# Attention pipeline rework: PE issue order of scores and values, per-map logits signalling between VectorE and ScalarE, VectorE step order

A Trainium2 kernel in raw Bass, reviewed for correctness before it was run.

## The reference

~~~python
import math
import jax
import jax.numpy as jnp
from jax import lax
import numpy as np
D_MODEL = 1024
BATCH = 1
SEQ = 1024
DEPTH = 2
CHUNK = 64
HEAD_DIM = 64
A_Q_HEADS = 6
A_KV_HEADS = 2
A_GROUP = A_Q_HEADS // A_KV_HEADS
WINDOW = 128
A_PREV_CHUNKS = WINDOW // CHUNK - 1
A_BAND = (A_PREV_CHUNKS + 1) * CHUNK
B_HEADS = 6
B_QK_DIM = 32
B_V_DIM = 2 * B_QK_DIM
Q_BLOCK = 128
POOL_WINDOWS = (2, 4, 8, 16)
C_GROUPS = len(POOL_WINDOWS)
C_GROUP_DIM = 64
A_WIDTH = A_Q_HEADS * HEAD_DIM
B_WIDTH = B_HEADS * B_V_DIM
C_WIDTH = C_GROUPS * C_GROUP_DIM
MIX_WIDTH = A_WIDTH + B_WIDTH + C_WIDTH
IN_SPLITS = (A_Q_HEADS * HEAD_DIM, A_KV_HEADS * HEAD_DIM, A_KV_HEADS * HEAD_DIM,
             B_HEADS * 2 * B_QK_DIM, B_HEADS * 2 * B_QK_DIM, B_WIDTH, C_WIDTH)
IN_WIDTH = sum(IN_SPLITS)
IN_OFFSETS = tuple(int(v) for v in np.cumsum(IN_SPLITS)[:-1])
N_REL_BUCKETS = 32
REL_MAX_DISTANCE = 128
N_ATTN_HEADS = A_Q_HEADS + B_HEADS
D_FF = 2816
CONV_WIDTH = 3
LN_EPS = 1e-5
SUBLN_EPS = 1e-5
NEG_INF = -1e30
ALPHA = (2 * DEPTH) ** 0.25
BETA = (8 * DEPTH) ** -0.25
kernel_name = 'hybrid_chunk_causal_encoder'
def layer_norm(x, g, b):
    xf = x.astype(jnp.float32)
    mu = jnp.mean(xf, axis=-1, keepdims=True)
    var = jnp.mean(jnp.square(xf - mu), axis=-1, keepdims=True)
    y = (xf - mu) * lax.rsqrt(var + LN_EPS) * g.astype(jnp.float32) + b.astype(jnp.float32)
    return y.astype(x.dtype)
def t5_bucket(rel):
    half = N_REL_BUCKETS // 2
    max_exact = half // 2
    n = jnp.abs(rel)
    large = max_exact + (jnp.log(jnp.maximum(n, 1).astype(jnp.float32) / max_exact)
                         / math.log(REL_MAX_DISTANCE / max_exact) * (half - max_exact)).astype(jnp.int32)
    large = jnp.minimum(large, half - 1)
    return jnp.where(rel > 0, half, 0) + jnp.where(n < max_exact, n, large)
def swa_sink_attention(q, k, v, sink, bias):
    b, s = q.shape[0], q.shape[1]
    nc = s // CHUNK
    qc = q.reshape(b, nc, CHUNK, A_KV_HEADS, A_GROUP, HEAD_DIM)
    def band(t):
        tc = t.reshape(b, nc, CHUNK, A_KV_HEADS, HEAD_DIM)
        tp = jnp.pad(tc, ((0, 0), (A_PREV_CHUNKS, 0), (0, 0), (0, 0), (0, 0)))
        return jnp.concatenate([tp[:, i:i + nc] for i in range(A_PREV_CHUNKS + 1)], axis=2)
    kb, vb = band(k), band(v)
    logits = jnp.einsum('bcqkgd,bcjkd->bckgqj', qc, kb).astype(jnp.float32) * (HEAD_DIM ** -0.5)
    logits = logits + bias.astype(jnp.float32).reshape(A_KV_HEADS, A_GROUP, CHUNK, A_BAND)
    key_chunk = jnp.arange(nc)[:, None] - A_PREV_CHUNKS + jnp.arange(A_BAND)[None, :] // CHUNK
    valid = key_chunk >= 0
    logits = jnp.where(valid[None, :, None, None, None, :], logits, NEG_INF)
    sink_logit = jnp.broadcast_to(
        sink.astype(jnp.float32).reshape(A_KV_HEADS, A_GROUP)[None, None, :, :, None, None],
        logits.shape[:-1] + (1,))
    p = jax.nn.softmax(jnp.concatenate([logits, sink_logit], axis=-1), axis=-1)[..., :-1]
    o = jnp.einsum('bckgqj,bcjkd->bcqkgd', p.astype(v.dtype), vb)
    return o.reshape(b, s, A_WIDTH)
def diff_attention(q, k, v, lam, lam_init, subln_g, bias_table):
    b, s = q.shape[0], q.shape[1]
    nb = s // Q_BLOCK
    qb = jnp.moveaxis(q.reshape(b, nb, Q_BLOCK, B_HEADS, 2, B_QK_DIM), 1, 0)
    k_pos = jnp.arange(s)
    k_chunk = k_pos // CHUNK
    def block(args):
        qblk, bi = args
        q_pos = bi * Q_BLOCK + jnp.arange(Q_BLOCK)
        bias = bias_table[t5_bucket(k_pos[None, :] - q_pos[:, None])]
        logits = jnp.einsum('bqhtd,bkhtd->bhtqk', qblk, k).astype(jnp.float32) * (B_QK_DIM ** -0.5)
        logits = logits + jnp.transpose(bias, (2, 0, 1)).astype(jnp.float32)[None, :, None]
        mask = k_chunk[None, :] <= (q_pos // CHUNK)[:, None]
        p = jax.nn.softmax(jnp.where(mask, logits, NEG_INF), axis=-1)
        w = p[:, :, 0] - lam * p[:, :, 1]
        return jnp.einsum('bhqk,bkhe->bqhe', w.astype(v.dtype), v)
    o = lax.map(block, (qb, jnp.arange(nb)))
    o = jnp.moveaxis(o, 0, 1).reshape(b, s, B_HEADS, B_V_DIM)
    of = o.astype(jnp.float32)
    of = of * lax.rsqrt(jnp.mean(jnp.square(of), axis=-1, keepdims=True) + SUBLN_EPS)
    of = of * subln_g.astype(jnp.float32) * (1.0 - lam_init)
    return of.reshape(b, s, B_WIDTH).astype(v.dtype)
def multiscale_pool(xc, w_pool, scale):
    b, s = xc.shape[0], xc.shape[1]
    xg = xc.astype(jnp.float32).reshape(b, s, C_GROUPS, C_GROUP_DIM)
    cs = jnp.cumsum(xg, axis=1)
    t = jnp.arange(s) + 1
    outs = []
    for g, w in enumerate(POOL_WINDOWS):
        c = cs[:, :, g]
        lag = jnp.pad(c, ((0, 0), (w, 0), (0, 0)))[:, :s]
        cnt = jnp.minimum(t, w).astype(jnp.float32)[None, :, None]
        outs.append((c - lag) / cnt - xg[:, :, g])
    y = jnp.stack(outs, axis=2).astype(xc.dtype)
    y = jnp.einsum('bsgc,gcd->bsgd', y, w_pool)
    return y.reshape(b, s, C_WIDTH) * scale
def conv_gated_mlp(x, w_up, conv_w, conv_b, w_down):
    s = x.shape[1]
    h = x @ w_up
    hp = jnp.pad(h, ((0, 0), (CONV_WIDTH - 1, 0), (0, 0)))
    hc = conv_b + hp[:, 0:s] * conv_w[0]
    for i in range(1, CONV_WIDTH):
        hc = hc + hp[:, i:i + s] * conv_w[i]
    g, u = jnp.split(hc, 2, axis=-1)
    return (jax.nn.silu(g) * u) @ w_down
def setup_inputs(seed: int = 0) -> dict:
    key = jax.random.key(seed)
    ks = jax.random.split(key, 24)
    f32 = jnp.float32
    nrm = lambda k, shape, sc: jax.random.normal(k, shape, f32) * sc
    return {
        'x': nrm(ks[0], (BATCH, SEQ, D_MODEL), 1.0),
        'w_in': nrm(ks[1], (DEPTH, D_MODEL, IN_WIDTH), D_MODEL ** -0.5),
        'a_sink': nrm(ks[2], (DEPTH, A_Q_HEADS), 0.5),
        'lam_q1': nrm(ks[3], (DEPTH, B_QK_DIM), 0.1),
        'lam_k1': nrm(ks[4], (DEPTH, B_QK_DIM), 0.1),
        'lam_q2': nrm(ks[5], (DEPTH, B_QK_DIM), 0.1),
        'lam_k2': nrm(ks[6], (DEPTH, B_QK_DIM), 0.1),
        'b_subln_g': 1.0 + nrm(ks[7], (DEPTH, B_V_DIM), 0.02),
        'c_pool_w': nrm(ks[8], (DEPTH, C_GROUPS, C_GROUP_DIM, C_GROUP_DIM), C_GROUP_DIM ** -0.5),
        'c_scale': 1.0 + nrm(ks[9], (DEPTH, C_WIDTH), 0.1),
        'w_o': nrm(ks[10], (DEPTH, MIX_WIDTH, D_MODEL), BETA * MIX_WIDTH ** -0.5),
        'ln1_g': 1.0 + nrm(ks[11], (DEPTH, D_MODEL), 0.02),
        'ln1_b': nrm(ks[12], (DEPTH, D_MODEL), 0.02),
        'w_up': nrm(ks[13], (DEPTH, D_MODEL, 2 * D_FF), D_MODEL ** -0.5),
        'conv_w': nrm(ks[14], (DEPTH, CONV_WIDTH, 2 * D_FF), CONV_WIDTH ** -0.5),
        'conv_b': nrm(ks[15], (DEPTH, 2 * D_FF), 0.02),
        'w_down': nrm(ks[16], (DEPTH, D_FF, D_MODEL), BETA * D_FF ** -0.5),
        'ln2_g': 1.0 + nrm(ks[17], (DEPTH, D_MODEL), 0.02),
        'ln2_b': nrm(ks[18], (DEPTH, D_MODEL), 0.02),
        'rel_bias': nrm(ks[19], (N_REL_BUCKETS, N_ATTN_HEADS), 0.5),
    }
def reference(x, w_in, a_sink, lam_q1, lam_k1, lam_q2, lam_k2, b_subln_g, c_pool_w, c_scale,
              w_o, ln1_g, ln1_b, w_up, conv_w, conv_b, w_down, ln2_g, ln2_b, rel_bias):
    b, s, _ = x.shape
    f32 = jnp.float32
    qi = jnp.arange(CHUNK)[:, None]
    kj = jnp.arange(A_BAND)[None, :]
    bias_a = jnp.transpose(rel_bias[t5_bucket(kj - A_PREV_CHUNKS * CHUNK - qi)][..., :A_Q_HEADS], (2, 0, 1))
    bias_table_b = rel_bias[:, A_Q_HEADS:]
    for l in range(DEPTH):
        h = x @ w_in[l]
        aq, ak, av, bq, bk, bv, cx = jnp.split(h, IN_OFFSETS, axis=-1)
        oa = swa_sink_attention(aq.reshape(b, s, A_Q_HEADS, HEAD_DIM),
                                ak.reshape(b, s, A_KV_HEADS, HEAD_DIM),
                                av.reshape(b, s, A_KV_HEADS, HEAD_DIM), a_sink[l], bias_a)
        lam_init = 0.8 - 0.6 * math.exp(-0.3 * l)
        lam = (jnp.exp(jnp.sum(lam_q1[l].astype(f32) * lam_k1[l].astype(f32)))
               - jnp.exp(jnp.sum(lam_q2[l].astype(f32) * lam_k2[l].astype(f32))) + lam_init)
        ob = diff_attention(bq.reshape(b, s, B_HEADS, 2, B_QK_DIM),
                            bk.reshape(b, s, B_HEADS, 2, B_QK_DIM),
                            bv.reshape(b, s, B_HEADS, B_V_DIM), lam, lam_init, b_subln_g[l], bias_table_b)
        oc = multiscale_pool(cx, c_pool_w[l], c_scale[l])
        mixed = jnp.concatenate([oa, ob, oc], axis=-1) @ w_o[l]
        x = layer_norm(ALPHA * x + mixed, ln1_g[l], ln1_b[l])
        x = layer_norm(ALPHA * x + conv_gated_mlp(x, w_up[l], conv_w[l], conv_b[l], w_down[l]),
                       ln2_g[l], ln2_b[l])
    return x
_drawn_inputs = setup_inputs
def setup_inputs(seed=0):
    import zlib
    import numpy as np
    out = dict(_drawn_inputs(seed))
    spreads = {}
    factors = {'a_sink': 8.0,
     'lam_q1': 8.0,
     'lam_k1': 3.223,
     'lam_q2': 3.785,
     'lam_k2': 3.257,
     'b_subln_g': 8.0,
     'conv_b': 6.463}
    for name, (base, spread) in spreads.items():
        noise = np.random.default_rng([zlib.crc32(name.encode()), seed]).standard_normal(out[name].shape)
        drawn = base * np.exp(spread * noise) if base else spread * noise
        out[name] = jnp.asarray(drawn.astype(out[name].dtype))
    for name, factor in factors.items():
        out[name] = (out[name] * factor).astype(out[name].dtype)
    return out
~~~

## The kernel before

This version passed the check below.

Parts that the change does not touch are left out, as marked.

~~~python
import math
from contextlib import ExitStack, contextmanager
import numpy as np
import concourse.bass as bass
from concourse import mybir
F32 = mybir.dt.float32
F32R = mybir.dt.float32r
I32 = mybir.dt.int32
ALU = mybir.AluOpType
ACT = mybir.ActivationFunctionType
AX = mybir.AxisListType
P = 128
DEPTH, S, D = 2, 1024, 1024
KT = D // P
TT = S // P
HALF = 512
HD = 64
A_HEADS, B_HEADS, QK = 6, 6, 32
PAIRS = 3
A_W, KV_W, B_W, C_W = 384, 128, 384, 256
COL_AQ, COL_AK, COL_AV = 0, A_W, A_W + KV_W
COL_BQ = A_W + 2 * KV_W
COL_BK, COL_BV = COL_BQ + B_W, COL_BQ + 2 * B_W
COL_C = COL_BQ + 3 * B_W
D_FF = 2816
FT = D_FF // P
GROUPS = FT // 2
POOL_WINDOWS = (2, 4, 8, 16)
PADC = 16
NEAR = 256
REL = 384
BUCKETS, MAX_DISTANCE = 32, 128
ALPHA = (2 * DEPTH) ** 0.25
SCALE_A, SCALE_B = HD ** -0.5, QK ** -0.5
EPS = 1e-5
MASKED = -1e30
LAM_INIT = [0.8 - 0.6 * math.exp(-0.3 * l) for l in range(DEPTH)]
SLOTS = 4
TILES = 4 + 4 * PAIRS + KT + 2 * FT + FT
UNITS = 2 * TT
TAP = [0, 44, 128]
LN_G, LN_B = [88, 104], [96, 112]
CONV_B, C_SCALE, SUB_G = 172, 216, 218
SINK, NEG_SINK, NEG_LAM = 224, 230, 236
NPRM = 256
class Count:
# ... lines 47 to 51 left out
    def value(self, ahead=0):
        return self.base + (self.n + ahead) * self.step
def hold(eng, passed):
    eng.sem_inc(passed, 1)
ROOT_STEPS = 8
# ... lines 57 to 67 left out
@contextmanager
def repeat(eng, times, per):
    start = {c: (c.base, c.n) for c in per}
    with eng.Fori(0, times) as i:
# ... lines 72 to 78 left out
def encoder(nc, x, w_in, a_sink, lam_q1, lam_k1, lam_q2, lam_k2, b_subln_g, c_pool_w, c_scale, w_o,
            ln1_g, ln1_b, w_up, conv_w, conv_b, w_down, ln2_g, ln2_b, rel_bias,
            onehot, mask_a, mask_b, pool_ratio, identity, out, rep_dram, near_dram, prm_dram):
    with ExitStack() as ctx:
        def sb(name, cols, dt=F32):
            return ctx.enter_context(nc.sbuf_tensor(name, [P, cols], dt))
# ... lines 85 to 94 left out
        w_raw = w_raw_t[:, :].rearrange("p (n c) -> p n c", n=SLOTS)
        def over(name, tensor, cols):
            return nc.alloc_sbuf_tensor_at(name, [P, cols], F32R, offset=at[tensor])
        w_lo = over("w_lo", "w_raw", SLOTS * 1024)[:, :].rearrange("p (n c) -> p n c", n=SLOTS)
# ... lines 99 to 112 left out
        pool_w = k_b[:, 0:256].rearrange("p (c n) -> p c n", c=2)
        def exps(u, m):
            at = 2048 * (u % 2) + 1024 * m
            return scores[:, at:at + 1024]
# ... lines 117 to 119 left out
        pt = ctx.enter_context(nc.psum_tensor("psum", [P, 8 * HALF], F32))
# ... lines 121 to 125 left out
        turned = ps[:, 2048:3072]
        def out_bank(u):
            at = 3072 + HALF * (u % 2)
            return ps[:, at:at + HALF]
        def sem(name):
            return ctx.enter_context(nc.semaphore(name))
# ... lines 132 to 303 left out
        def _(pe):
# ... lines 305 to 308 left out
            pending = [False]
            def retire(mm):
                if pending[0]:
                    mm.then_inc(s["w_used"], 1)
                    pending[0] = False
            def take():
                pe.wait_ge(s["ring_free"], free.up())
                uses[0] += 1
                return ring(uses[0] - 1)
            def tile_in():
                pe.wait_ge(s["w_ready"], ready.up())
                slots[0] += 1
                return (slots[0] - 1) % SLOTS
            def dense(hi, lo, first=None):
                n = tile_in()
                o = take()
                for k in range(KT):
# ... lines 326 to 328 left out
                    wl = w_lo[:, n, k * P:(k + 1) * P]
                    for w, v in ((wh, hi), (wh, lo), (wl, hi)):
                        for h in range(2):
                            mm = nc.tensor.matmul(o[:, h * HALF:(h + 1) * HALF], w,
                                                  v[:, k, h * HALF:(h + 1) * HALF],
                                                  start=(k == 0 and w is wh and v is hi),
                                                  stop=(k == KT - 1 and w is wl))
                            retire(mm)
                mm.then_inc(s["ring_full"], 1)
                pending[0] = True
            def turn8(dst, src, signal):
                for k in range(8):
                    mm = nc.tensor.transpose(dst[:, k * P:(k + 1) * P], src(k), ident)
                    retire(mm)
                mm.then_inc(signal, 1)
            pe.wait_ge(s["small"], 16 * 11)
            pe.wait_ge(s["rep_ready"], 1)
            for h in range(12):
                if h >= 2:
                    pe.wait_ge(s["rep_copied"], h - 1)
                nc.tensor.matmul(out_bank(h)[:, 0:REL], bias_rep[:, h, :], oh, start=True,
                                 stop=True).then_inc(s["rep_full"], 1)
            pe.wait_ge(s["stage"], 16 * 20)
            for l in range(DEPTH):
                for g, n in ((0, 120), (1, 91)):
                    at = (l * 2 + g) * P
                    mm = nc.tensor.transpose(turned[:, at:at + n], stage[0:n, l, g, :], ident[0:n, 0:n])
            mm.then_inc(s["prm_turned"], 1)
            for t in range(TT):
                pe.wait_ge(x_landed[t], 16)
                o = take()
                turn8(o, lambda k: x_in[:, t, k * P:(k + 1) * P], s["ring_full"])
            x_ready.up(TT)
            v_cop = Count(s["v_copied"])
            weights, t_cop = Count(s["weights"]), Count(s["turned_copied"])
            o_read, m_cop = Count(s["o_read"]), Count(s["mix_copied"])
            tok_ready = Count(s["tok_ready"])
            mix_low, z_ready = Count(s["mix_low"]), Count(s["z_ready"])
            hid_low, d_free = Count(s["hid_low"]), Count(s["down_free"])
            pooled = Count(s["pooled"])
            def attention(kind):
                maps = 2 if kind == "b" else 1
                values = v_b if kind == "b" else v_a
                o_seen, m_seen = o_read.n, m_cop.n
                for step in range(UNITS + 3):
                    if step < UNITS:
                        u = step
                        t, h = divmod(u, 2)
                        for m in range(maps):
                            o = take()
                            if kind == "b":
                                r, n, lo = HD * h + QK * m, QK, 0
                                keys = k_b
                            else:
                                r, n, lo = HD * h, HD, max(0, t - 1)
                                keys = k_a
                            width = (t + 1 - lo) * P
                            for c in range(0, width, HALF):
                                e = min(c + HALF, width)
                                mm = nc.tensor.matmul(o[:, c:e], q_t[r:r + n, t * P:(t + 1) * P],
                                                      keys[r:r + n, lo * P + c:lo * P + e],
                                                      start=True, stop=True)
                            mm.then_inc(s["ring_full"], 1)
                    u = step - 2
                    if 0 <= u < UNITS:
                        t, h = divmod(u, 2)
                        lo = 0 if kind == "b" else max(0, t - 1)
                        pe.wait_ge(s["turned_copied"], t_cop.up())
                        if u >= 2:
                            pe.wait_ge(s["o_read"], o_read.base + o_seen + u - 1)
                        if u >= 3 and h == 1:
                            pe.wait_ge(s["mix_copied"], m_cop.base + m_seen + (u - 1) // 2)
                        for b in range(lo, t + 1):
                            mm = nc.tensor.matmul(out_bank(u)[:, 0:HD],
                                                  exps(u, 1)[:, (b - lo) * P:(b - lo + 1) * P],
                                                  values[:, b, HD * h:HD * (h + 1)],
                                                  start=(b == lo), stop=(b == t))
                        mm.then_inc(s["pv"], 1)
                    u = step - 1
                    if 0 <= u < UNITS:
                        t, h = divmod(u, 2)
                        lo = 0 if kind == "b" else max(0, t - 1)
                        pe.wait_ge(s["weights"], weights.up())
                        for b in range(t + 1 - lo):
                            mm = nc.tensor.transpose(turned[:, b * P:(b + 1) * P],
                                                     exps(u, 0)[:, b * P:(b + 1) * P], ident)
                            if b < t - lo:
                                retire(mm)
                        mm.then_inc(s["w_turned"], 1)
                    u = step - 3
                    if 0 <= u and u % 2 == 1:
                        if kind == "b":
                            pe.wait_ge(s["tok_ready"], tok_ready.up(2))
                        else:
                            pe.wait_ge(s["o_read"], o_read.base + o_seen + u + 1)
                        nc.tensor.transpose(out_bank(u)[:, P:2 * P], tok[:, (u // 2) % 2, :], ident)\
                            .then_inc(s["mix_turned"], 1)
                o_read.up(UNITS)
                m_cop.up(TT)
            def norm():
                for step in range(TT + 2):
                    t = step - 2
                    if t >= 0:
                        pe.wait_ge(s["z_ready"], z_ready.up())
                        o = take()
                        turn8(o, lambda k: z[:, t % 2, k * P:(k + 1) * P], s["ring_full"])
                    if step < TT:
                        turn8(down(step), lambda k: x_sum[:, k, step * P:(step + 1) * P], s["ln_full"])
                x_ready.up(TT)
            per_pair = 3 + 2 * UNITS + 1 + UNITS
            per_layer = 6 + PAIRS * per_pair + KT + 2 * FT + 2 * TT
            counts = {free: per_layer, ready: TILES, x_ready: 2 * TT,
                      v_cop: 1 + PAIRS, weights: 2 * UNITS * PAIRS,
                      t_cop: 2 * UNITS * PAIRS, o_read: 2 * UNITS * PAIRS, m_cop: 2 * TT * PAIRS, tok_ready: UNITS * PAIRS,
                      mix_low: KT, z_ready: 2 * TT, hid_low: FT, d_free: GROUPS * KT, pooled: 2}
            with repeat(pe, DEPTH, counts) as l:
                slots[0] = 0
                pe.wait_ge(s["x_split"], x_ready.value())
                dense(x_hi, x_lo)
                dense(x_hi, x_lo)
                dense(x_hi, x_lo)
                pe.wait_ge(s["ring_free"], free.value(1))
                turn8(turned, lambda k: q_t[:, k * P:(k + 1) * P], s["v_turned"])
                v_cop.up()
                dense(x_hi, x_lo)
                for c in range(2):
# ... lines 455 to 458 left out
                    for h in range(2):
# ... lines 460 to 462 left out
                        retire(mm) if h == 0 else None
                    mm.then_inc(s["ring_full"], 1)
                with repeat(pe, PAIRS, {free: per_pair, ready: 4, v_cop: 1,
                                        weights: 2 * UNITS, t_cop: 2 * UNITS, o_read: 2 * UNITS,
# ... lines 467 to 469 left out
                    dense(x_hi, x_lo)
                    pe.wait_ge(s["ring_free"], free.value(2))
                    pe.wait_ge(s["v_copied"], v_cop.value())
                    turn8(turned, lambda k: exps(1, 1)[:, k * P:(k + 1) * P], s["v_turned"])
                    pe.wait_ge(s["v_copied"], v_cop.up())
                    attention("b")
                    dense(x_hi, x_lo)
                    pe.wait_ge(s["ring_free"], free.value(2))
                    attention("a")
                slots[0] = 0
                for j in range(KT):
                    dense(x_hi, x_lo, first=mix_low if j == 0 else None)
                mix_low.up(KT)
                pe.wait_ge(s["ring_free"], free.value(2))
                norm()
                pe.wait_ge(s["x_split"], x_ready.value())
# ... lines 486 to 488 left out
                def down_group(g):
                    pe.wait_ge(s["hid_low"], hid_low.up(2))
                    a, b = tile_in(), tile_in()
                    for d in range(KT):
                        pe.wait_ge(s["down_free"], d_free.up())
                        o = down(d)
                        for j, n in ((0, a), (1, b)):
                            wh, wl = (w[:, n, d * P:(d + 1) * P] for w in (w_hi, w_lo))
                            for q, (w, v) in enumerate(((wh, 0), (wh, 1), (wl, 0))):
                                for h in range(2):
# ... lines 499 to 503 left out
                                    if d == KT - 1 and j == 0 and q == 2 and h == 1:
                                        mm.then_inc(s["w_used"], 1)
                        mm.then_inc(s["down_full"], 1)
                    pending[0] = True
                slots[0] = 0
# ... lines 509 to 524 left out
        def _(act):
# ... lines 526 to 538 left out
            for h in range(12):
                flat = rep_dram[h].rearrange("p c -> (p c)")[P:P + P * (REL - 1)]
                act.dma_start(near[:, h, :], flat.rearrange("(p c) -> p c", c=REL - 1)[:, 0:NEAR])\
                    .then_inc(s["near_landed"], 16)
            act.wait_ge(s["lam_sum"], 1)
            nc.scalar.activation(stat[:, 0:4], stat[:, 4:8], ACT.Exp).then_inc(s["lam_exp"], 1)
            act.wait_ge(s["prm_made"], 1)
            for l in range(DEPTH):
# ... lines 547 to 554 left out
            act.wait_ge(s["near_stored"], 16 * 12)
            act.dma_start(table_b[:, :, 3 * NEAR:], near_dram[0, 1].rearrange("h p c -> p h c"))\
                .then_inc(s["tables"], 16)
            v_turned, logits = Count(s["v_turned"]), Count(s["logits"])
            w_turned, m_turned = Count(s["w_turned"]), Count(s["mix_turned"])
            prm_landed, mix_copied = Count(s["prm_landed"], 16), Count(s["mix_copied"])
            full, ln_stats = Count(s["ring_full"], n=TT), Count(s["ln_stats"])
            prod = Count(s["prod"])
            def col(c):
                return prm[:, c:c + 1] if type(c) is int else prm[:, bass.ds(c, 1)]
            def attention(kind, p):
                maps = 2 if kind == "b" else 1
                scale = SCALE_B if kind == "b" else SCALE_A
                for step in range(UNITS + 3):
                    if step < UNITS:
                        u = step
                        t, h = divmod(u, 2)
                        width = (t + 1) * P if kind == "b" else min(t + 1, 2) * P
                        act.wait_ge(s["logits"], logits.up())
                        st = stat[:, 16 * (u % 2):16 * (u % 2) + 16]
                        for m in range(maps):
                            e = nc.scalar.activation(exps(u, m)[:, 0:width], exps(u, m)[:, 0:width], ACT.Exp,
                                                     bias=st[:, 2 + m:3 + m], scale=scale,
                                                     accum_out=st[:, 4 + m:5 + m])
                        if kind == "a":
                            e = nc.scalar.activation(st[:, 5:6], st[:, 3:4], ACT.Exp, bias=st[:, 2:3])
                        e.then_inc(s["probs"], 1)
                    u = step - 1
                    if 0 <= u < UNITS:
                        t = u // 2
                        width = (t + 1) * P if kind == "b" else min(t + 1, 2) * P
                        act.wait_ge(s["w_turned"], w_turned.up())
                        nc.scalar.copy(exps(u, 1)[:, 0:width], turned[:, 0:width]).then_inc(s["turned_copied"], 1)
                    u = step - 3
                    if 0 <= u and u % 2 == 1:
                        t = u // 2
                        act.wait_ge(s["mix_turned"], m_turned.up())
                        tile = p if kind == "a" else p + PAIRS
                        scale_by = 1.0 if kind == "a" else prm[:, SUB_G:SUB_G + 1]
                        dst = mix_t[:, bass.ds(tile * S + t * P, P)]
                        nc.scalar.activation(dst, out_bank(u)[:, P:2 * P], ACT.Copy, scale=scale_by)\
                            .then_inc(s["mix_copied"], 1)
                        mix_copied.up()
            def norm():
                for step in range(TT + 1):
                    if step < TT:
                        t = step
                        act.wait_ge(s["ln_stats"], ln_stats.up())
                        st = stat[:, 16 * (t % 2):16 * (t % 2) + 16]
                        nc.scalar.activation(z[:, t % 2, :], down(t), ACT.Identity, bias=st[:, 15:16],
                                             scale=st[:, 14:15]).then_inc(s["z_ready"], 1)
                    if step >= 1:
                        x_parts(step - 1)
            counts = {v_turned: 1 + PAIRS, logits: 2 * UNITS * PAIRS, w_turned: 2 * UNITS * PAIRS,
                      m_turned: 2 * TT * PAIRS, prm_landed: 1, mix_copied: 2 * TT * PAIRS,
                      xt: 2 * TT, ln_stats: 2 * TT, prod: FT,
                      full: 6 + PAIRS * (4 + 3 * UNITS) + KT + 2 * FT + 2 * TT}
            with repeat(act, DEPTH, counts) as l:
                act.wait_ge(s["prm_landed"], prm_landed.up())
                act.wait_ge(s["v_turned"], v_turned.up())
                nc.scalar.copy(v_a, turned.rearrange("p (t c) -> p t c", t=TT)).then_inc(s["v_copied"], 1)
                full.up(6)
                with repeat(act, PAIRS, {v_turned: 1, logits: 2 * UNITS, w_turned: 2 * UNITS,
                                         m_turned: 2 * TT, mix_copied: 2 * TT,
                                         full: 4 + 3 * UNITS}) as p:
                    act.wait_ge(s["v_turned"], v_turned.up())
                    nc.scalar.copy(v_b, turned.rearrange("p (t c) -> p t c", t=TT)).then_inc(s["v_copied"], 1)
                    attention("b", p)
                    act.dma_start(table_a, near_dram[p, 0].rearrange("h p c -> p h c"))\
                        .then_inc(s["tables"], 16)
                    attention("a", p)
                    act.dma_start(table_b[:, :, 3 * NEAR:], near_dram[p + 1, 1].rearrange("h p c -> p h c"))\
                        .then_inc(s["tables"], 16)
                    full.up(4 + 3 * UNITS)
                act.wait_ge(s["mix_copied"], mix_copied.value())
                for k in range(KT):
                    nc.scalar.copy(x_hi[:, k, :], mix[:, k, :]).then_inc(s["mix_high"], 1)
                full.up(KT)
                norm()
                full.up(TT)
                def conv_group(f):
                    for j in range(2):
                        for v in range(2):
                            act.wait_ge(s["ring_full"], full.up())
                            if v == 0 and prod.n - prod0[0] >= 2:
                                act.wait_ge(s["hid_low"], prod.value(-1))
                            c = f + (j + v * FT)
                            nc.scalar.activation(conv[:, j, v, :], ring(v), ACT.Identity,
                                                 bias=col(c + CONV_B), scale=col(c + TAP[2]))\
                                .then_inc(s["tap0"], 1)
                        act.wait_ge(s["ring_free"], full.value(1))
                        nc.scalar.activation(conv[:, j, 0, :], conv[:, j, 0, :], ACT.Silu)\
                            .then_inc(s["gate"], 1)
# ... lines 648 to 652 left out
                conv_group(0)
                with repeat(act, GROUPS // 2, {full: 8, prod: 4}) as i:
                    conv_group(i * 4 + 2)
                    conv_group(i * 4 + 4)
                norm()
                full.up(TT)
            act.wait_ge(s["tables"], 16 * (1 + 2 * PAIRS * DEPTH))
        @block.vector
        def _(dve):
# ... lines 662 to 668 left out
            uses = [0]
            def got():
                dve.wait_ge(s["ring_full"], full.up())
                uses[0] += 1
                return ring(uses[0] - 1)
# ... lines 674 to 676 left out
            for h in range(12):
# ... lines 678 to 684 left out
                nc.vector.tensor_scalar(rep[:, h % 2, :], out_bank(h)[:, 0:REL], over_scale, None,
                                        ALU.mult).then_inc(s["rep_copied"], 1)
            pairs = lam_in.rearrange("p l (v a) d -> p l v a d", a=2)
            then(nc.vector.tensor_tensor(lam_prod, pairs[:, :, :, 0, :], pairs[:, :, :, 1, :], ALU.mult))
# ... lines 689 to 696 left out
            for t in range(TT):
# ... lines 698 to 703 left out
                nc.vector.tensor_copy(x_new[:, t % 2, :, :], o.rearrange("p (k c) -> p k c", k=KT))\
                    .then_inc(s["ring_free"], 1)
                dve.wait_ge(s["ring_free"], full.value(2))
                dve.sem_inc(s["x_tile"], 1)
            x_low(TT - 1)
# ... lines 709 to 719 left out
            for l in range(DEPTH):
                at = (l * 2 + 1) * P + 90
                nc.vector.tensor_scalar(prm_all[:, l, SUB_G:SUB_G + 1], turned[:, at:at + 1],
                                        1.0 - LAM_INIT[l], None, ALU.mult)
                nc.vector.tensor_scalar(prm_all[:, l, NEG_SINK:NEG_SINK + 6],
                                        prm_all[:, l, SINK:SINK + 6], -1.0, None, ALU.mult)
                for a, b in ((120, 128), (219, 224), (237, 256)):
                    nc.vector.memset(prm_all[:, l, a:b], 0.0)
            dve.wait_ge(s["lam_exp"], 1)
            for l in range(DEPTH):
                i = nc.vector.scalar_tensor_tensor(prm_all[:, l, NEG_LAM:NEG_LAM + 1],
                                                   stat[:, 2 * l + 1:2 * l + 2], -LAM_INIT[l],
                                                   stat[:, 2 * l:2 * l + 1], ALU.add, ALU.subtract)
            i.then_inc(s["prm_made"], 1)
            dve.wait_ge(s["near_stored"], 16 * 12)
            dve.wait_ge(s["prm_stored"], 16 * DEPTH)
            split = Count(s["x_split"], n=TT)
            v_turned, probs = Count(s["v_turned"]), Count(s["probs"])
            w_turned, pv = Count(s["w_turned"]), Count(s["pv"])
            tables, mix_high = Count(s["tables"], 16), Count(s["mix_high"])
            ln_full, tap0 = Count(s["ln_full"]), Count(s["tap0"])
            gate, hid_high = Count(s["gate"]), Count(s["hid_high"])
            d_full = Count(s["down_full"])
            prm_landed = Count(s["prm_landed"], 16)
            weights = Count(s["weights"])
            o_read, inv = Count(s["o_read"]), Count(s["inv_ready"])
            def col(c):
                return prm[:, c:c + 1] if type(c) is int else prm[:, bass.ds(c, 1)]
            def attention(kind, p):
                maps = 2 if kind == "b" else 1
                scale = SCALE_B if kind == "b" else SCALE_A
                pv0 = pv.n
                for step in range(UNITS + (3 if kind == "b" else 2)):
                    if step < UNITS:
                        u = step
                        t, h = divmod(u, 2)
                        st = stat[:, 16 * (u % 2):16 * (u % 2) + 16]
                        width = (t + 1) * P if kind == "b" else min(t + 1, 2) * P
                        if u >= 2:
                            dve.wait_ge(s["pv"], pv.base + pv0 + u - 1)
                        for m in range(maps):
                            o = got()
                            hold(dve, s["dve_passed"])
                            bias = table_b[:, h, S - width:] if kind == "b" else table_a[:, h, NEAR - width:]
                            nc.vector.tensor_tensor_reduce(exps(u, m)[:, 0:width], o[:, 0:width], bias, 1.0,
                                                           -3.0e38, ALU.add, ALU.max, st[:, m:m + 1])\
                                .then_inc(s["ring_free"], 1)
                        dve.wait_ge(s["ring_free"], full.value(2))
                        if kind == "b":
                            nc.vector.tensor_scalar(st[:, 2:4], st[:, 0:2], -scale, None, ALU.mult)\
                                .then_inc(s["logits"], 1)
                        else:
                            head = p + PAIRS * h
                            hold(dve, s["dve_passed"])
                            nc.vector.tensor_copy(st[:, 3:4], col(head + SINK))
                            nc.vector.tensor_scalar(st[:, 2:3], st[:, 0:1], -scale,
                                                    col(head + NEG_SINK), ALU.mult,
                                                    ALU.min).then_inc(s["logits"], 1)
                    u = step - 1
                    if 0 <= u < UNITS:
                        t, h = divmod(u, 2)
                        st = stat[:, 16 * (u % 2):16 * (u % 2) + 16]
                        dve.wait_ge(s["probs"], probs.up())
                        if kind == "b":
                            width = (t + 1) * P
                            then(nc.vector.reciprocal(st[:, 6:8], st[:, 4:6]))
                            then(nc.vector.tensor_scalar(st[:, 8:9], st[:, 4:5], st[:, 7:8],
                                                         prm[:, NEG_LAM:NEG_LAM + 1], ALU.mult, ALU.mult))
                            nc.vector.scalar_tensor_tensor(exps(u, 0)[:, 0:width], exps(u, 1)[:, 0:width],
                                                           st[:, 8:9], exps(u, 0)[:, 0:width],
                                                           ALU.mult, ALU.add).then_inc(s["weights"], 1)
                        else:
                            then(nc.vector.tensor_tensor(st[:, 8:9], st[:, 4:5], st[:, 5:6], ALU.add))
                            nc.vector.reciprocal(st[:, 6:7], st[:, 8:9]).then_inc(s["weights"], 1)
                            dve.wait_ge(s["weights"], weights.value(1))
                        weights.up()
                    u = step - 2
                    if 0 <= u < UNITS:
                        t, h = divmod(u, 2)
                        st = stat[:, 16 * (u % 2):16 * (u % 2) + 16]
                        raw = o_tmp[:, u % 2, :]
                        dst = tok[:, t % 2, HD * h:HD * (h + 1)]
                        dve.wait_ge(s["pv"], pv.up())
                        if kind == "b":
                            nc.vector.tensor_scalar(raw, out_bank(u)[:, 0:HD], st[:, 6:7], None, ALU.mult)\
                                .then_inc(s["o_read"], 1)
                            dve.wait_ge(s["o_read"], o_read.value(1))
                            nc.vector.tensor_tensor_reduce(dst, raw, raw, 1.0 / HD, 0.0, ALU.mult, ALU.add,
                                                           st[:, 9:10]).then_inc(s["var_ready"], 1)
                        else:
                            nc.vector.tensor_scalar(dst, out_bank(u)[:, 0:HD], st[:, 6:7], None, ALU.mult)\
                                .then_inc(s["o_read"], 1)
                        o_read.up()
                    u = step - 3
                    if kind == "b" and u >= 0:
                        st = stat[:, 16 * (u % 2):16 * (u % 2) + 16]
                        dve.wait_ge(s["inv_ready"], inv.up())
                        nc.vector.tensor_scalar(tok[:, (u // 2) % 2, HD * (u % 2):HD * (u % 2 + 1)],
                                                o_tmp[:, u % 2, :], st[:, 11:12], None, ALU.mult)\
                            .then_inc(s["tok_ready"], 1)
            o_tmp = stat[:, 32:160].rearrange("p (n c) -> p n c", n=2)
            def copy_out(dst, src=None, scalar=None):
                o = got()
                if scalar is None:
                    nc.vector.tensor_copy(dst, o).then_inc(s["ring_free"], 1)
                else:
                    nc.vector.tensor_scalar(dst, o, scalar, None, ALU.mult).then_inc(s["ring_free"], 1)
                dve.wait_ge(s["ring_free"], full.value(2))
            def norm(which):
                g_all = prm[:, LN_G[which]:LN_G[which] + KT][:, :, None].to_broadcast([P, KT, P])
                b_all = prm[:, LN_B[which]:LN_B[which] + KT][:, :, None].to_broadcast([P, KT, P])
                for step in range(TT + 3):
                    if step < TT:
                        t = step
                        st = stat[:, 16 * (t % 2):16 * (t % 2) + 16]
                        bn = stat[:, 32 + 16 * (t % 2):48 + 16 * (t % 2)]
                        dve.wait_ge(s["ln_full"], ln_full.up())
                        nc.vector.bn_stats(bn[:, 0:6], down(t)[:, 0:HALF])
# ... lines 838 to 841 left out
                        nc.vector.scalar_tensor_tensor(st[:, 15:16], bn[:, 12:13], -1.0, st[:, 14:15],
                                                       ALU.mult, ALU.mult).then_inc(s["ln_stats"], 1)
                    t = step - 2
                    if 0 <= t < TT:
# ... lines 846 to 850 left out
                        nc.vector.tensor_tensor(xn, o.rearrange("p (k c) -> p k c", k=KT), g_all, ALU.mult)\
                            .then_inc(s["ring_free"], 1)
                        dve.wait_ge(s["ring_free"], full.value(2))
                        nc.vector.tensor_tensor(xn, xn, b_all, ALU.add).then_inc(s["x_tile"], 1)
                    if step >= 3:
                        x_low(step - 3)
# ... lines 857 to 883 left out
            with repeat(dve, DEPTH, counts) as l:
# ... lines 885 to 892 left out
                pool_windows(0)
                dve.wait_ge(s["ring_full"], full.value(2))
                copy_out(scores[:, PADC:PADC + S])
                dve.wait_ge(s["prm_landed"], prm_landed.up())
                copy_out(mix[:, 6, :], scalar=prm[:, C_SCALE:C_SCALE + 1])
                pool_windows(1)
                copy_out(mix[:, 7, :], scalar=prm[:, C_SCALE + 1:C_SCALE + 2])
                dve.wait_ge(s["v_turned"], v_turned.up())
                hold(dve, s["dve_passed"])
                with repeat(dve, PAIRS, {full: per_pair, done: 3 * UNITS, o_read: 2 * UNITS, inv: UNITS, v_turned: 1, probs: 2 * UNITS,
# ... lines 903 to 907 left out
                    for dst in (q_t, k_b, exps(1, 1)):
                        copy_out(dst)
                    dve.wait_ge(s["v_turned"], v_turned.up())
                    dve.wait_ge(s["tables"], tables.up())
                    attention("b", p)
# ... lines 913 to 919 left out
                for d in range(KT):
                    o = got()
                    nc.vector.tensor_tensor(x_sum[:, d, :], o, x_sum[:, d, :], ALU.add)\
                        .then_inc(s["ring_free"], 1)
                norm(0)
                def conv_group(f):
                    g = group[0] % 2
                    for j in range(2):
                        for v in range(2):
# ... lines 929 to 935 left out
                            nc.vector.scalar_tensor_tensor(
                                buf[:, 2:], o[:, 0:S - 2], col(c + TAP[0]), buf[:, 2:],
                                ALU.mult, ALU.add).then_inc(s["ring_free"], 1)
                        dve.wait_ge(s["ring_free"], full.value(2))
                        dve.wait_ge(s["gate"], gate.up())
                        nc.vector.tensor_tensor(conv[:, j, 1, :], conv[:, j, 0, :], conv[:, j, 1, :],
                                                ALU.mult).then_inc(s["prod"], 1)
                        dve.wait_ge(s["hid_high"], hid_high.up())
                        nc.vector.tensor_tensor(hid[:, g, j, 1, :], conv[:, j, 1, :],
# ... lines 945 to 995 left out
_INS = ["x", "w_in", "a_sink", "lam_q1", "lam_k1", "lam_q2", "lam_k2", "b_subln_g", "c_pool_w", "c_scale",
        "w_o", "ln1_g", "ln1_b", "w_up", "conv_w", "conv_b", "w_down", "ln2_g", "ln2_b", "rel_bias"]
def kernel(**inputs):
# ... lines 999 to 1003 left out
    for name in _INS + list(consts):
        a = np.ascontiguousarray(inputs[name] if name in inputs else consts[name])
        arrays[f"in_{name}"] = a
        args.append(nc.dram_tensor(f"in_{name}", a.shape, mybir.dt.from_np(a.dtype), kind="ExternalInput").ap())
    args.append(nc.dram_tensor("out_0", (1, S, D), F32, kind="ExternalOutput").ap())
    args.append(nc.dram_tensor("rep_scratch", (12, P, REL), F32, kind="Internal").ap())
    args.append(nc.dram_tensor("near_scratch", (PAIRS + 1, 2, 2, P, NEAR), F32, kind="Internal").ap())
    args.append(nc.dram_tensor("prm_scratch", (DEPTH, P, NPRM), F32, kind="Internal").ap())
# ... lines 1012 to 1015 left out
~~~

## The change

The change tightens the attention software pipeline. PE issues the value product of unit `u-2` between the two score maps of a differential unit, and VectorE finishes the previous unit's weights before it takes the next scores. VectorE then needs no separate wait on `pv` before overwriting an `exps` buffer, because the ring signal it already takes follows the last PE read. Each map signals `logits` by itself, so ScalarE can start the first exponential while VectorE still works on the second map.

~~~diff
--- before.py
+++ after.py
@@ -365,46 +365,46 @@
             tok_ready = Count(s["tok_ready"])
             mix_low, z_ready = Count(s["mix_low"]), Count(s["z_ready"])
             hid_low, d_free = Count(s["hid_low"]), Count(s["down_free"])
             pooled = Count(s["pooled"])
+            def scores_of(kind, u, m):
+                t, h = divmod(u, 2)
+                o = take()
+                if kind == "b":
+                    r, n, lo, keys = HD * h + QK * m, QK, 0, k_b
+                else:
+                    r, n, lo, keys = HD * h, HD, max(0, t - 1), k_a
+                width = (t + 1 - lo) * P
+                for c in range(0, width, HALF):
+                    e = min(c + HALF, width)
+                    mm = nc.tensor.matmul(o[:, c:e], q_t[r:r + n, t * P:(t + 1) * P],
+                                          keys[r:r + n, lo * P + c:lo * P + e],
+                                          start=True, stop=True)
+                mm.then_inc(s["ring_full"], 1)
+            def values_of(kind, u, o_seen, m_seen):
+                values = v_b if kind == "b" else v_a
+                t, h = divmod(u, 2)
+                lo = 0 if kind == "b" else max(0, t - 1)
+                pe.wait_ge(s["turned_copied"], t_cop.up())
+                if u >= 2:
+                    pe.wait_ge(s["o_read"], o_read.base + o_seen + u - 1)
+                if u >= 3 and h == 1:
+                    pe.wait_ge(s["mix_copied"], m_cop.base + m_seen + (u - 1) // 2)
+                for b in range(lo, t + 1):
+                    mm = nc.tensor.matmul(out_bank(u)[:, 0:HD],
+                                          exps(u, 1)[:, (b - lo) * P:(b - lo + 1) * P],
+                                          values[:, b, HD * h:HD * (h + 1)],
+                                          start=(b == lo), stop=(b == t))
+                mm.then_inc(s["pv"], 1)
             def attention(kind):
                 maps = 2 if kind == "b" else 1
-                values = v_b if kind == "b" else v_a
                 o_seen, m_seen = o_read.n, m_cop.n
                 for step in range(UNITS + 3):
-                    if step < UNITS:
-                        u = step
-                        t, h = divmod(u, 2)
-                        for m in range(maps):
-                            o = take()
-                            if kind == "b":
-                                r, n, lo = HD * h + QK * m, QK, 0
-                                keys = k_b
-                            else:
-                                r, n, lo = HD * h, HD, max(0, t - 1)
-                                keys = k_a
-                            width = (t + 1 - lo) * P
-                            for c in range(0, width, HALF):
-                                e = min(c + HALF, width)
-                                mm = nc.tensor.matmul(o[:, c:e], q_t[r:r + n, t * P:(t + 1) * P],
-                                                      keys[r:r + n, lo * P + c:lo * P + e],
-                                                      start=True, stop=True)
-                            mm.then_inc(s["ring_full"], 1)
-                    u = step - 2
-                    if 0 <= u < UNITS:
-                        t, h = divmod(u, 2)
-                        lo = 0 if kind == "b" else max(0, t - 1)
-                        pe.wait_ge(s["turned_copied"], t_cop.up())
-                        if u >= 2:
-                            pe.wait_ge(s["o_read"], o_read.base + o_seen + u - 1)
-                        if u >= 3 and h == 1:
-                            pe.wait_ge(s["mix_copied"], m_cop.base + m_seen + (u - 1) // 2)
-                        for b in range(lo, t + 1):
-                            mm = nc.tensor.matmul(out_bank(u)[:, 0:HD],
-                                                  exps(u, 1)[:, (b - lo) * P:(b - lo + 1) * P],
-                                                  values[:, b, HD * h:HD * (h + 1)],
-                                                  start=(b == lo), stop=(b == t))
-                        mm.then_inc(s["pv"], 1)
+                    for m in range(maps):
+                        if step < UNITS:
+                            scores_of(kind, step, m)
+                        if m == 0 and 2 <= step < UNITS + 2:
+                            values_of(kind, step - 2, o_seen, m_seen)
                     u = step - 1
                     if 0 <= u < UNITS:
                         t, h = divmod(u, 2)
                         lo = 0 if kind == "b" else max(0, t - 1)
@@ -569,11 +569,11 @@
                     if step < UNITS:
                         u = step
                         t, h = divmod(u, 2)
                         width = (t + 1) * P if kind == "b" else min(t + 1, 2) * P
-                        act.wait_ge(s["logits"], logits.up())
                         st = stat[:, 16 * (u % 2):16 * (u % 2) + 16]
                         for m in range(maps):
+                            act.wait_ge(s["logits"], logits.up())
                             e = nc.scalar.activation(exps(u, m)[:, 0:width], exps(u, m)[:, 0:width], ACT.Exp,
                                                      bias=st[:, 2 + m:3 + m], scale=scale,
                                                      accum_out=st[:, 4 + m:5 + m])
                         if kind == "a":
@@ -604,18 +604,18 @@
                         nc.scalar.activation(z[:, t % 2, :], down(t), ACT.Identity, bias=st[:, 15:16],
                                              scale=st[:, 14:15]).then_inc(s["z_ready"], 1)
                     if step >= 1:
                         x_parts(step - 1)
-            counts = {v_turned: 1 + PAIRS, logits: 2 * UNITS * PAIRS, w_turned: 2 * UNITS * PAIRS,
+            counts = {v_turned: 1 + PAIRS, logits: 3 * UNITS * PAIRS, w_turned: 2 * UNITS * PAIRS,
                       m_turned: 2 * TT * PAIRS, prm_landed: 1, mix_copied: 2 * TT * PAIRS,
                       xt: 2 * TT, ln_stats: 2 * TT, prod: FT,
                       full: 6 + PAIRS * (4 + 3 * UNITS) + KT + 2 * FT + 2 * TT}
             with repeat(act, DEPTH, counts) as l:
                 act.wait_ge(s["prm_landed"], prm_landed.up())
                 act.wait_ge(s["v_turned"], v_turned.up())
                 nc.scalar.copy(v_a, turned.rearrange("p (t c) -> p t c", t=TT)).then_inc(s["v_copied"], 1)
                 full.up(6)
-                with repeat(act, PAIRS, {v_turned: 1, logits: 2 * UNITS, w_turned: 2 * UNITS,
+                with repeat(act, PAIRS, {v_turned: 1, logits: 3 * UNITS, w_turned: 2 * UNITS,
                                          m_turned: 2 * TT, mix_copied: 2 * TT,
                                          full: 4 + 3 * UNITS}) as p:
                     act.wait_ge(s["v_turned"], v_turned.up())
                     nc.scalar.copy(v_b, turned.rearrange("p (t c) -> p t c", t=TT)).then_inc(s["v_copied"], 1)
@@ -749,33 +749,8 @@
                 maps = 2 if kind == "b" else 1
                 scale = SCALE_B if kind == "b" else SCALE_A
                 pv0 = pv.n
                 for step in range(UNITS + (3 if kind == "b" else 2)):
-                    if step < UNITS:
-                        u = step
-                        t, h = divmod(u, 2)
-                        st = stat[:, 16 * (u % 2):16 * (u % 2) + 16]
-                        width = (t + 1) * P if kind == "b" else min(t + 1, 2) * P
-                        if u >= 2:
-                            dve.wait_ge(s["pv"], pv.base + pv0 + u - 1)
-                        for m in range(maps):
-                            o = got()
-                            hold(dve, s["dve_passed"])
-                            bias = table_b[:, h, S - width:] if kind == "b" else table_a[:, h, NEAR - width:]
-                            nc.vector.tensor_tensor_reduce(exps(u, m)[:, 0:width], o[:, 0:width], bias, 1.0,
-                                                           -3.0e38, ALU.add, ALU.max, st[:, m:m + 1])\
-                                .then_inc(s["ring_free"], 1)
-                        dve.wait_ge(s["ring_free"], full.value(2))
-                        if kind == "b":
-                            nc.vector.tensor_scalar(st[:, 2:4], st[:, 0:2], -scale, None, ALU.mult)\
-                                .then_inc(s["logits"], 1)
-                        else:
-                            head = p + PAIRS * h
-                            hold(dve, s["dve_passed"])
-                            nc.vector.tensor_copy(st[:, 3:4], col(head + SINK))
-                            nc.vector.tensor_scalar(st[:, 2:3], st[:, 0:1], -scale,
-                                                    col(head + NEG_SINK), ALU.mult,
-                                                    ALU.min).then_inc(s["logits"], 1)
                     u = step - 1
                     if 0 <= u < UNITS:
                         t, h = divmod(u, 2)
                         st = stat[:, 16 * (u % 2):16 * (u % 2) + 16]
@@ -792,8 +767,31 @@
                             then(nc.vector.tensor_tensor(st[:, 8:9], st[:, 4:5], st[:, 5:6], ALU.add))
                             nc.vector.reciprocal(st[:, 6:7], st[:, 8:9]).then_inc(s["weights"], 1)
                             dve.wait_ge(s["weights"], weights.value(1))
                         weights.up()
+                    if step < UNITS:
+                        u = step
+                        t, h = divmod(u, 2)
+                        st = stat[:, 16 * (u % 2):16 * (u % 2) + 16]
+                        width = (t + 1) * P if kind == "b" else min(t + 1, 2) * P
+                        for m in range(maps):
+                            o = got()
+                            hold(dve, s["dve_passed"])
+                            bias = table_b[:, h, S - width:] if kind == "b" else table_a[:, h, NEAR - width:]
+                            nc.vector.tensor_tensor_reduce(exps(u, m)[:, 0:width], o[:, 0:width], bias, 1.0,
+                                                           -3.0e38, ALU.add, ALU.max, st[:, m:m + 1])\
+                                .then_inc(s["ring_free"], 1)
+                            dve.wait_ge(s["ring_free"], full.value(2))
+                            if kind == "b":
+                                nc.vector.tensor_scalar(st[:, 2 + m:3 + m], st[:, m:m + 1], -scale, None,
+                                                        ALU.mult).then_inc(s["logits"], 1)
+                            else:
+                                head = p + PAIRS * h
+                                hold(dve, s["dve_passed"])
+                                nc.vector.tensor_copy(st[:, 3:4], col(head + SINK))
+                                nc.vector.tensor_scalar(st[:, 2:3], st[:, 0:1], -scale,
+                                                        col(head + NEG_SINK), ALU.mult, ALU.min)\
+                                    .then_inc(s["logits"], 1)
                     u = step - 2
                     if 0 <= u < UNITS:
                         t, h = divmod(u, 2)
                         st = stat[:, 16 * (u % 2):16 * (u % 2) + 16]
~~~

## The check

The check is the build for the chip, then a run in the instruction-level simulator with its race detector on. The run must end, and the outputs must be finite and agree with the reference within bounds. The ways it can end:

A. it passes
B. a data race: two accesses to the same memory (SBUF, PSUM or DRAM) that nothing orders, a PSUM bank conflict among them
C. a semaphore race: a wait that different increments can meet, or an increment or clear that is not ordered with a wait and can change what the wait sees
D. deadlock or hang: instructions wait on each other for ever, whether the build finds the cycle, the simulator stops, or the run times out
E. NaN or inf turns up in an output or on the way
F. wrong values: finite, but they differ from the reference by more than the check allows
G. a read of memory that was never written or still holds another tile's data, or an access out of bounds
H. the build refuses the kernel: no space, an operand or instruction that the hardware rules do not allow, or a check of the builder such as low-precision accumulation
I. the chip stops the program with an error

## The review, before the run

**Removed `pv` wait (the place deserving least trust).** The old `dve.wait_ge(s["pv"], pv.base + pv0 + u - 1)` kept VectorE from overwriting `exps(u, m)`, the same bytes as unit `u-2`, while PE still read them. What orders each half now:

- `exps(u,0)`: PE transposes `exps(u-2,0)` at its step `u-1`, before `scores_of(kind, u, 0)` at step `u`. The `ring_full` that `got()` takes follows those reads.
- `exps(u,1)`, kind b: PE runs `values_of(kind, step - 2, ...)` after map 0 and before map 1. The `ring_full` of map 1 therefore follows the last read of `exps(u-2,1)`. ScalarE's copy into that half is upstream, through `turned_copied`.
- `exps(u,1)`, kind a: only ScalarE writes it, after `w_turned(u)`. PE issues that transpose at step `u+1`, and PV(u-2) ran at step `u`.
- ScalarE's exponentials of `u-2`: VectorE took `probs(u-2)` in step `u-1`.

All this relies on a later matmul's increment covering earlier PE reads. TensorE matmuls complete in program order (the Trainium skill, "TensorE: Matmul & The Clock Gate"), and `retire` already depends on it.

For `u < 2` the old code had no such wait either. The dense tiles between the attentions order those units.

**Deadlock, step n of kind b.**
- VectorE: weights(n-1) needs `probs(n-1)`, from ScalarE step n-1.
- PE: scores(n,0) needs the ring slot freed at VectorE step n-1.
- PE: PV(n-2) needs `turned_copied(n-2)` and the mix copy of n-4, both ScalarE step n-1, and `o_read` through unit n-4, VectorE step n-2.
- PE: scores(n,1) needs the slot of (n-1,1).
- VectorE: map 1 waits behind PV(n-2), none of whose inputs is later than step n-1.
- PE: transpose(n-1) needs weights(n-1), now the first work of VectorE step n.

There is no cycle. Kind a keeps its PE order, and its chain also reaches back only to earlier steps.

**Counts.** `logits` rises twice per unit in b and once in a: 16·2 + 16 = 48 = `3 * UNITS` per pair and 144 per layer. Both `repeat` dictionaries on ScalarE say so, and ScalarE waits once per map. `free`, `t_cop`, `weights`, `o_read`, `m_cop` and VectorE's `done` keep their numbers. `values_of` is called once for each of steps 2 to 17, under `m == 0`. `probs` still rises once, on the last activation.

**VectorE read after write.** `st[:, m:m+1]` is read after `dve.wait_ge(s["ring_free"], full.value(2))`, now inside the map loop. `full.n` has advanced only for the maps taken so far, so the wait covers exactly that reduction and cannot overrun.

**`stat` columns.** ScalarE may read column 2 and write 4 while VectorE writes 1 and 3; the bytes are disjoint. The next same-parity write of columns 0 to 3 follows `probs(u-2)`. Column 6 is rewritten one step after its use, column 8 two steps after. Columns 9 and 11 keep their order.

**PSUM.** Ring slots are taken in the same order on both sides, and PV writes an `out_bank`, outside the ring. Its `o_read` and `mix_copied` guards moved with it. From step 2 on, `turned` is still rewritten only after the `turned_copied` wait in the same step. No accumulation group is open in a bank that the moved matmuls share.

**Boundaries.** At steps 16 and 17 the values still run while scores stop. VectorE skips scores but finishes weights and outputs. `pending` and `retire` are untouched in the transposes. `pv0` is merely unused.

**Tables.** The DMAs that refill `table_a` and `table_b` follow the last `logits` wait, and each map's signal comes after its table read.

**Numerics.** The arithmetic is the same; one two-column scale became two one-column scales. No new operand shape is doubtful.

Chances: A 89, B 4, C 1, D 3, E 0.5, F 1, G 0.5, H 1, I 0.

Forecast: A

## The result

The version passed the check.

## Which parts matter

Each of these was run through the same check:

- the change without its part at lines 369 to 406 (from `def attention(kind):`) of the kernel before: failed with a data race ("RaceCondition: Single-core race (core 0) / WRITE(area) without proper synchronization with prior op READ(area) which is PE instruction #444, but this WRITE is only synchronized with PE instructions through #443. / Prior Instruction I-2002 :  PE Matmult wait:S[turned_copied]>=R[PE_tmp_1989] out=[dt.float32@psum_set+3072:[[4096, 128], [1, 64]]] in=[dt.float32@area_set+2048:[[11264, 128], [1, 64]], dt.float32@area_set+6144:[[11264, 128], [1, 128]]] start_tensor_calc=True stop_tensor_calc=True tile_size=(128, 128) tile_position=(0, 0)  update:S[pv]++1")
- the change without its part at lines 753 to 777 (from `if step < UNITS:`) of the kernel before: was refused by the build ("AssertionError: (SemaphoreHandle(name='ring_full', num=100), 100, 52) /   line 1035, in kernel: encoder(nc, *args) /   line 660, in encoder: @block.vector")
- the change without its part at lines 796 to 796 (from `u = step - 2`) of the kernel before: was refused by the build ("AssertionError: (SemaphoreHandle(name='ring_full', num=100), 4, 52) /   line 987, in kernel: encoder(nc, *args) /   line 660, in encoder: @block.vector")

## Why

The change drops the `pv` wait that VectorE made before overwriting an `exps` buffer. It replaces the wait with an order inside PE's own instruction stream. That is the riskiest place, and one run tests it directly.

**`exps(u,1)`, differential kind.** `exps` alternates by `u % 2`, so VectorE's reduction for unit `u` writes the bytes that PE's value product of unit `u-2` reads.
- PE now runs `scores_of(kind, step, 0)`, then `values_of(kind, step - 2, ...)` under `if m == 0`, then `scores_of(kind, step, 1)`.
- Map 1's `mm.then_inc(s["ring_full"], 1)` therefore comes after the value product. VectorE's `got()` for map 1 waits for that increment before it writes.

With the PE part left out, both score maps are issued before the value product, and the `pv` wait is still gone. That run failed with a data race: the write is "only synchronized with PE instructions through #443", and the prior read is #444.
- The read's matmul waits on `turned_copied`, updates `pv`, writes `psum_set+3072` and has both start and stop set. It is therefore an even unit with a single block, so `t = 0` and `u = 0`.
- In the old order, `scores(2,1)` needs one matmul (width 256) and stands directly before that value product, which matches #443 and #444.
- The message does not name the writing engine. VectorE's reduction into `exps(2,1)` is the reading that fits.
- The single-map kind has the same PE order in both versions, so the raced unit must be of kind "b".

**`exps(u,0)`.** PE transposes `exps(u-2,0)` in its step `u-1`, before the map 0 scores of step `u`. Map 0's `ring_full` covers those reads in both PE orders.

**`exps(u,1)`, single-map kind.** Only ScalarE writes it, after `act.wait_ge(s["w_turned"], w_turned.up())`. PE issues that transpose in step `u+1`, after the value product of `u-2` in step `u`.

**`logits`.** VectorE raises it twice per unit in kind b and once in kind a, so 32 + 16 = 48 = `3 * UNITS` per pair. ScalarE waits once per map, and its dictionaries say `3 * UNITS` for a pair and `3 * UNITS * PAIRS` for a layer. Leaving one at a factor of 2 would put later waits out of step or trip the count assertion at build time (not run).

**Per-map scale.** `dve.wait_ge(s["ring_free"], full.value(2))` moved inside the map loop. It orders the reduction into `st[:, m:m + 1]` before the scale that reads it.

**Progress.** Map 1 scores of step `n` wait behind the value product of `n-2`. That product needs ScalarE's turned copy and mix copy from step `n-1` and VectorE's `o_read` from step `n-2`. Each of these waits points to an earlier step.

**The other two runs.** They show only that the VectorE block moved as a pair of edits.
- With the old block kept as well, `ring_full` counts 4 + 2·48 = 100 against 52.
- With the new block missing, it counts 4 against 52.
- Both are refused during the build by an assertion on these counts.

**What the evidence does not settle.** No run keeps the new PE order with VectorE's old order of scores before weights. By reading, that order also looks race-free and free of a cycle. No run leaves out ScalarE's per-map wait or its counts. No timing is shown, so any gain in overlap is open.

## On a chip

The removed `pv` wait now rests on PE finishing its reads in program order. The race detector's "through #443" wording is in keeping with this, and the Trainium skill page "TensorE: Matmul & The Clock Gate" states that matmuls start and complete in order. Nothing shown comes from a run on a chip.

## The review in hindsight

The review was right, and it named the deciding place: "PE runs `values_of(kind, step - 2, ...)` after map 0 and before map 1. The `ring_full` of map 1 therefore follows the last read of `exps(u-2,1)`." The run without the PE part confirms it, because the race appears at exactly that read once the value product falls behind both maps.

It also treated the two kinds separately. That matters, since the single-map kind has the same PE order before and after and is safe for a different reason.

The `logits` arithmetic (48 per pair) was worked with numbers. So was the deadlock trace, whose `o_read` and mix-copy bounds come out right when recounted. The review states the assumption behind the argument, that a later matmul's increment covers earlier PE reads, and supports it. No real flaw stands out.

## What to carry to other kernels

When a wait is removed because another signal is said to cover it, find the last read of the buffer in the reader's instruction stream and check that the increment sits after it, for each half of the buffer and each mode of the loop. Such a removal may depend on a reorder on another engine: here the same VectorE code raced when PE issued both score maps first. An increment attached to a matmul covers that matmul and the matmuls issued before it on PE, and not the next one.
